# A change to a kernel

A Trainium2 kernel in Tile for eight cores. Each change is traced through the code before it is run; then its result is given, and at the end why.

## The inputs

From the reference program:

~~~python
D_MODEL = 1024
BATCH = 1
SEQ = 1024
DEPTH = 2
N_MIXERS = 2
N_HEADS = 16
HEAD_DIM = D_MODEL // N_HEADS
Q_BLOCK = 128
SSM_GROUP = 16
N_GROUPS = D_MODEL // SSM_GROUP
SSM_STATE = 64
D_FF = 4 * D_MODEL
DT_MIN = 0.001
DT_MAX = 0.1
EPS = 1e-6
N_ATTN_LAYERS = (DEPTH + 1) // 2
N_SSM_LAYERS = DEPTH // 2
kernel_name = "fox_s5_interleaved_hybrid"
_drawn_inputs = setup_float32
def setup_float32(seed: int = 0) -> dict:
    key = jax.random.key(0)
    ks = jax.random.split(key, 20)
    D, H, G, P, C = D_MODEL, N_HEADS, N_GROUPS, SSM_STATE, SSM_GROUP
    nA, nS = N_ATTN_LAYERS, N_SSM_LAYERS
    nrm = jax.random.normal
    x = nrm(ks[0], (BATCH, SEQ, D), jnp.float32)
    norm_mix_g = 1.0 + 0.02 * nrm(ks[1], (DEPTH, D), jnp.float32)
    norm_mlp_g = 1.0 + 0.02 * nrm(ks[2], (DEPTH, D), jnp.float32)
    attn_w_in = nrm(ks[3], (nA, D, 3 * D + H), jnp.float32) * D ** -0.5
    attn_b_f = jax.random.uniform(ks[4], (nA, H), jnp.float32, 1.0, 6.0)
    attn_q_g = 1.0 + 0.02 * nrm(ks[5], (nA, HEAD_DIM), jnp.float32)
    attn_k_g = 1.0 + 0.02 * nrm(ks[6], (nA, HEAD_DIM), jnp.float32)
    attn_w_out = nrm(ks[7], (nA, D, D), jnp.float32) * D ** -0.5
    ssm_w_in = nrm(ks[8], (nS, D, D), jnp.float32) * D ** -0.5
    ssm_a_re = -0.5 * (1.0 + 0.02 * nrm(ks[9], (nS, G, P), jnp.float32))
    ssm_a_im = jnp.broadcast_to(jnp.pi * jnp.arange(P, dtype=jnp.float32), (nS, G, P))
    ssm_b_re = nrm(ks[10], (nS, G, P, C), jnp.float32) * (2.0 * C) ** -0.5
    ssm_b_im = nrm(ks[11], (nS, G, P, C), jnp.float32) * (2.0 * C) ** -0.5
    ssm_c_re = nrm(ks[12], (nS, G, C, P), jnp.float32) * (2.0 * P) ** -0.5
    ssm_c_im = nrm(ks[13], (nS, G, C, P), jnp.float32) * (2.0 * P) ** -0.5
    ssm_log_dt = jax.random.uniform(ks[14], (nS, G), jnp.float32,
                                    math.log(DT_MIN), math.log(DT_MAX))
    ssm_d = nrm(ks[15], (nS, D), jnp.float32)
    ssm_w_glu = nrm(ks[16], (nS, D, 2 * D), jnp.float32) * D ** -0.5
    mlp_w1 = nrm(ks[17], (DEPTH, D, D_FF), jnp.float32) * D ** -0.5
    mlp_w2 = nrm(ks[18], (DEPTH, D_FF, D), jnp.float32) * D_FF ** -0.5
    return {"x": x, "norm_mix_g": norm_mix_g, "norm_mlp_g": norm_mlp_g,
            "attn_w_in": attn_w_in, "attn_b_f": attn_b_f, "attn_q_g": attn_q_g,
            "attn_k_g": attn_k_g, "attn_w_out": attn_w_out,
            "ssm_w_in": ssm_w_in, "ssm_a_re": ssm_a_re, "ssm_a_im": ssm_a_im,
            "ssm_b_re": ssm_b_re, "ssm_b_im": ssm_b_im, "ssm_c_re": ssm_c_re,
            "ssm_c_im": ssm_c_im, "ssm_log_dt": ssm_log_dt, "ssm_d": ssm_d,
            "ssm_w_glu": ssm_w_glu, "mlp_w1": mlp_w1, "mlp_w2": mlp_w2}
def setup_float32(seed=0):
    import zlib
    import numpy as np
    out = dict(_drawn_inputs(seed))
    spreads = {}
    factors = {'norm_mix_g': 4.603,
     'attn_q_g': 8.0,
     'attn_k_g': 8.0,
     'ssm_a_re': 64.0,
     'ssm_a_im': 27.104,
     'ssm_b_re': 35.448,
     'ssm_b_im': 38.448,
     'ssm_c_re': 37.176,
     'ssm_c_im': 39.352,
     'ssm_log_dt': 33.6,
     'norm_mlp_g': 6.731}
    for name, (base, spread) in spreads.items():
        noise = np.random.default_rng([zlib.crc32(name.encode()), seed]).standard_normal(out[name].shape)
        drawn = base * np.exp(spread * noise) if base else spread * noise
        out[name] = __import__('jax').numpy.asarray(drawn.astype(out[name].dtype))
    for name, factor in factors.items():
        out[name] = (out[name] * factor).astype(out[name].dtype)
    return out
def setup_inputs():
    return {k: jnp.asarray(v).astype(jnp.bfloat16) for k, v in setup_float32(0).items()}
~~~

## The kernel

This version passes the check below. Parts that the changes do not touch are left out, as marked.

~~~python
import math
import concourse.bass as bass
from concourse import mybir
from concourse.masks import make_identity
ALL = [list(range(8))]
F32 = mybir.dt.float32
BF = mybir.dt.bfloat16
FP16 = mybir.dt.float16
ACT = mybir.ActivationFunctionType
OP = mybir.AluOpType
AX = mybir.AxisListType
CORES = ("core_a", "core_b", "hbm")
PC = ((0, 1), (1, 1), (2, 2), (4, 2), (6, 2))
KP = [(q, k - k0) for q, (k0, n) in enumerate(PC) for k in range(k0, k0 + n)]
P = 128
D = 1024
S = 1024
KT = 8
HD = 64
L = 16
NCH = S // L
EPS = 1e-6
EARLY = 2
TWO_PI = 2.0 * math.pi
C1 = 6.28125
C2 = TWO_PI - 6.28125
MAGIC = 12582912.0
PI_CLAMP = 3.1415925
MASK = -1.0e30
# ... lines 30 to 43 left out
def kernel(tc, ins, outs):
    nc = tc.nc
    V, A, T, G = nc.vector, nc.scalar, nc.tensor, nc.gpsimd
    out = outs[0]
    from contextlib import ExitStack
    with ExitStack() as st:
        st.enter_context(tc.manual_schedule())
        cst = st.enter_context(tc.tile_pool(name="cst", bufs=1))
        wp = st.enter_context(tc.tile_pool(name="wp", bufs=1))
        wk = st.enter_context(tc.tile_pool(name="wk", bufs=2))
        big = st.enter_context(tc.tile_pool(name="big", bufs=1))
        at_st = ExitStack()
        at = at_st.enter_context(tc.tile_pool(name="at", bufs=1))
        ps_st = ExitStack()
        psp = ps_st.enter_context(tc.tile_pool(name="psp", bufs=2, space=bass.MemoryType.PSUM))
        prn = [0]
        def pr_at(b, dt=F32):
            return psp.tile([P, 512 if dt == F32 else 1024], dt, tag=f"p{b}", name="psr", bufs=1, offset=2048 * b)
        def pr(dt=F32):
            prn[0] += 1
            return pr_at((prn[0] - 1) % 8, dt)
        def pt2(dt=F32):
            return psp.tile([P, 1024 if dt == F32 else 2048], dt, tag="c", name="psc", offset=4096)
        def pta(dt=F32):
            return psp.tile([P, 512 if dt == F32 else 1024], dt, tag="a", name="psa", offset=0)
        def ptb(dt=F32):
            return psp.tile([P, 512 if dt == F32 else 1024], dt, tag="b", name="psb", offset=12288)
        idf = cst.tile([P, P], F32, name="idf")
        make_identity(nc, idf[:])
        idh = cst.tile([P, P], FP16, name="idh")
        V.tensor_copy(idh[:], idf[:])
        idb = cst.tile([P, P], BF, name="idb")
        V.tensor_copy(idb[:], idf[:])
        mhalf = cst.tile([P, 8], F32, name="mhalf")
        G.memset(mhalf[:], -0.5)
        wz = cst.tile([P, 512], BF, name="wz")
        G.memset(wz[:], 0.0)
        def warm(n, bank, cols=512):
            t = bank()
            for _ in range(n):
                T.matmul(t[:, 0:cols], lhsT=wz[:, 0:P], rhs=wz[:, 0:cols], start=True, stop=True)
        hT = [at.tile([P, 8, n, P], FP16, name=f"hT{q}") for q, (k0, n) in enumerate(PC)]
        ag_st = ExitStack()
        ccx = ag_st.enter_context(tc.collective(replica_groups=ALL, shared_outs=[h[:] for h in hT], sems=len(PC)))
        xo = big.tile([P, D], BF, name="xo", tag="res", bufs=3)
        nc.sync.dma_start(out=xo[:], in_=ins["x"][0])
        gg = cst.tile([32, P], BF, name="gg")
# ... lines 91 to 94 left out
        wq = at.tile([P, KT, 386], BF, name="wq")
        qkg = cst.tile([P, 2], BF, name="qkg")
        bfb = cst.tile([P, 2], BF, name="bfb")
        def wq_load(segs, h):
            for s in segs:
                nc.sync.dma_start(
                    out=wq[:, 4 * h:4 * h + 4, s * P:(s + 1) * P],
                    in_=win[:, 4 * h:4 * h + 4, bass.ds(pid * P + s * D, P)]
                )
# ... lines 104 to 108 left out
        def qk_small():
            with nc.allow_non_contiguous_dma(reason="small parameters"):
                nc.sync.dma_start(out=bfb[:], in_=ins["attn_b_f"][0].partition_broadcast(P))
                for hh in range(2):
                    nc.sync.dma_start(out=qkg[hh * 64:hh * 64 + 64, 0:1], in_=ins["attn_q_g"].rearrange("o d -> d o"))
                    nc.sync.dma_start(out=qkg[hh * 64:hh * 64 + 64, 1:2], in_=ins["attn_k_g"].rearrange("o d -> d o"))
        pa_ = cst.tile([P, 3, 4], BF, name="pa_")
        Bb = cst.tile([P, 2, 4, 16], BF, name="Bb")
        Cn = cst.tile([P, 2, 2, 64], BF, name="Cn")
        dv = cst.tile([P, 1], BF, name="dv")
        def load16(src, name, after=None):
            t = wp.tile([P, 8, D], BF, name=name, tag="w16", bufs=5)
            if after is not None:
                G.tensor_copy(t[0:1, 0, 0:1], after[0:1].rearrange("p a b c -> p (a b c)")[:, 0:1] if len(after.shape) == 4
                              else after[0:1, 0, 0:1])
            nc.sync.dma_start(out=t[:], in_=src)
            return t
        def rows(w):
            return w.rearrange("(k p) c -> p k c", p=P)
        def load_w1(l, after=None):
            t = wp.tile([P, KT, 512], BF, name=f"w1_{l}", tag="w1")
            if after is not None:
                G.tensor_copy(t[0:1, 0, 0:1], after[0:1, 0, 0:1])
            nc.sync.dma_start(out=t[:], in_=rows(ins["mlp_w1"][l]))
            return t
        w2v = [ins["mlp_w2"][l].rearrange("(r f p) c -> p f r c", p=P, f=4) for l in range(2)]
        def small_loads():
            with nc.allow_non_contiguous_dma(reason="small parameters"):
                nc.sync.dma_start(out=dv[:], in_=ins["ssm_d"].rearrange("o d -> d o"))
                for g2 in range(2):
# ... lines 139 to 141 left out
                    nc.sync.dma_start(out=pa_[hs, 2, :],
                                        in_=ins["ssm_log_dt"][0].rearrange("(q g) -> g q", g=2)[g2].partition_broadcast(64))
                    for ri, nm_ in enumerate(("ssm_b_re", "ssm_b_im")):
                        nc.sync.dma_start(out=Bb[hs, ri], in_=ins[nm_][0].rearrange("(q g) p c -> g p q c", g=2)[g2])
                for ri, nm_ in enumerate(("ssm_c_re", "ssm_c_im")):
                    for dup in range(2):
                        nc.sync.dma_start(out=Cn[:, ri, dup, :], in_=ins[nm_][0].rearrange("g c p -> (g c) p"))
        gall = cst.tile([P, 4, KT], F32, name="gall")
        gmf, glf = gall[:, 0:2, :], gall[:, 2:4, :]
        scv = cst.tile([P, 2], F32, name="scv")
        def rstd(ss, n, m, name):
            t = wk.tile([P, m], F32, name=name + "a", tag="rs_a%d" % m, bufs=4)
            G.tensor_scalar(out=t[:], in0=ss, scalar1=1.0 / n, scalar2=EPS, op0=OP.mult, op1=OP.add)
            r = wk.tile([P, m], F32, name=name + "b", tag="rs_b%d" % m, bufs=4)
            G.tensor_tensor(out=r[:], in0=t[:], in1=mhalf[:, 0:m], op=OP.pow)
            return r
# ... lines 158 to 162 left out
        dum = cst.tile([P, 2], F32, name="dum")
        A.activation(out=dum[:, 0:1], in_=mhalf[:, 0:1], func=ACT.Softplus)
        junk = wk.tile([P, D], BF, name="junk", bufs=1)
        ss0 = wk.tile([P, 1], F32, name="ss0")
        A.activation(out=junk[:], in_=xo[:], func=ACT.Square, accum_out=ss0[:])
        r0 = rstd(ss0[:], D, 1, "r0")
        xn = at.tile([P, D], FP16, name="xn")
        hq = []
# ... lines 171 to 173 left out
        for q, (k0, n) in enumerate(PC):
# ... lines 175 to 178 left out
            dst = at.tile([P, n, P], FP16, name=f"hq{q}")
            V.tensor_tensor(out=dst[:], in0=tp[:, 0:n * P].rearrange("p (k t) -> p k t", k=n),
                            in1=gmf[:, 0, k0:k0 + n].unsqueeze(2).to_broadcast([P, n, P]), op=OP.mult)
            hq.append(dst)
            if q == 1:
# ... lines 184 to 191 left out
        w03 = wp.tile([P, 8, D], BF, name="w2_0_3", tag="w16", bufs=5)
        w2[0].append(w03)
        for q in range(len(PC)):
            inc = ccx.remote_dma_broadcast_einops(hT[q][:], hq[q][:], remote_sem=ccx.sems[q],
                                                  repeat="R p k t -> S p R k t")
            ccx.wait_inc(ccx.sems[q], inc, acquire=[hT[q][:]])
        ag_st.close()
        one1 = cst.tile([P, 1], F32, name="one1")
        G.memset(one1[:], 1.0)
        tri = cst.tile([P, P], F32, name="tri")
# ... lines 202 to 204 left out
        ones = cst.tile([P, P], F32, name="ones")
        G.memset(ones[:], 1.0)
        mkq = cst.tile([P, P], BF, name="mkq")
# ... lines 208 to 210 left out
        qT = [at.tile([66, S], FP16, name="qT0"), at.tile([P, S], FP16, name="qT1")]
        kT = [at.tile([66, S], FP16, name="kT0"), at.tile([P, S], FP16, name="kT1")]
        AR = [slice(64, 66), slice(0, 2)]
        A0 = [slice(64, 65), slice(0, 1)]
        G.memset(qT[1][0:64, :], 0.0)
        G.memset(kT[1][0:64, :], 0.0)
        for hh in range(2):
            G.memset(qT[hh][AR[hh], :], 1.0)
            G.memset(qT[hh][A0[hh], :], 64.0)
        bm = cst.tile([P, 4, 32], F32, name="bm")
        G.memset(bm[:], 1.0)
# ... lines 222 to 226 left out
        NA = (L + 1) * 4
        NR = 4 * NCH
        io = cst.tile([P, L + 1], F32, name="io")
        G.iota(io[:], pattern=[[1, L + 1]], base=0, channel_multiplier=0, allow_small_or_imprecise_dtypes=True)
        ion = cst.tile([P, NCH], F32, name="ion")
        G.iota(ion[:], pattern=[[1, NCH]], base=0, channel_multiplier=0, allow_small_or_imprecise_dtypes=True)
        vv = at.tile([P, 8, 2, HD + 1], BF, name="vv")
        G.memset(vv[:, :, :, HD:HD + 1], 1.0)
        ka = at.tile([P, 8, 2, 2], FP16, name="ka")
        snd = big.tile([P, 8, P], BF, name="snd", tag="snd")
        fb = at.tile([P, 8, 2], F32, name="fb")
        V.tensor_scalar(out=scv[:, 0:1], in0=qkg[:, 0:1], scalar1=0.125, scalar2=None, op0=OP.mult)
        V.tensor_copy(scv[:, 1:2], qkg[:, 1:2])
        sc = {}
        def sm(name, n=4):
            sc[name] = cst.tile([P, n], F32, name="s_" + name)
            return sc[name][:]
        def tt(o, a, b, op):
            V.tensor_tensor(out=o, in0=a, in1=b, op=op)
        def ts(o, a, s1, op0, s2=None, op1=OP.bypass):
            if s2 is None:
                V.tensor_scalar(out=o, in0=a, scalar1=s1, scalar2=None, op0=op0)
            else:
                V.tensor_scalar(out=o, in0=a, scalar1=s1, scalar2=s2, op0=op0, op1=op1)
        def stt(o, a, s, b, op0, op1):
            V.scalar_tensor_tensor(out=o, in0=a, scalar=s, in1=b, op0=op0, op1=op1)
        def gtt(o, a, b, op):
            G.tensor_tensor(out=o, in0=a, in1=b, op=op)
        def gts(o, a, s1, op0, s2=None, op1=OP.bypass):
            if s2 is None:
                G.tensor_scalar(out=o, in0=a, scalar1=s1, scalar2=None, op0=op0)
            else:
                G.tensor_scalar(out=o, in0=a, scalar1=s1, scalar2=s2, op0=op0, op1=op1)
        def reduce_angle(o, a, tmp):
            gts(tmp, a, 1.0 / TWO_PI, OP.mult, MAGIC, OP.add)
            gts(tmp, tmp, -MAGIC, OP.add)
            gts(o, tmp, -C1, OP.mult)
            gtt(o, o, a, OP.add)
            gts(tmp, tmp, -C2, OP.mult)
            gtt(o, o, tmp, OP.add)
            gts(o, o, PI_CLAMP, OP.min, -PI_CLAMP, OP.max)
        ang = cst.tile([P, NA + NR], F32, name="ang")
        angt = cst.tile([P, NA + NR], F32, name="angt")
        angr = cst.tile([P, NA + NR], F32, name="angr")
        mg = cst.tile([P, L + 1, 4], F32, name="mg")
        rx = cst.tile([P, L + 1, 4], F32, name="rx")
        mone = cst.tile([P, 4], F32, name="mone")
        are, aim, ldt, dt = sm("are"), sm("aim"), sm("ldt"), sm("dt")
        xx, th, thr, tmp4, tnh, phi, phr = (sm(n_) for n_ in ("xx", "th", "thr", "tmp4", "tnh", "phi", "phr"))
        em1, mag, den, rden, t1, t2 = (sm(n_) for n_ in ("em1", "mag", "den", "rden", "t1", "t2"))
        def prep_a():
            G.memset(mone[:], -1.0)
            G.tensor_copy(are, pa_[:, 0, :])
            G.tensor_copy(aim, pa_[:, 1, :])
            A.activation(out=dt, in_=pa_[:, 2, :], func=ACT.Exp)
            gtt(t1, are, are, OP.mult)
            gtt(t2, aim, aim, OP.mult)
            gtt(den, t1, t2, OP.add)
            gtt(rden, den, mone[:], OP.pow)
            gtt(xx, dt, are, OP.mult)
            gtt(th, dt, aim, OP.mult)
            A.activation(out=tnh, in_=xx, func=ACT.Tanh, scale=0.5)
            gtt(rx[:], io[:].unsqueeze(2).to_broadcast([P, L + 1, 4]), xx.unsqueeze(1).to_broadcast([P, L + 1, 4]), OP.mult)
            A.activation(out=mg[:], in_=rx[:], func=ACT.Exp)
            reduce_angle(thr, th, tmp4)
            gts(phi, thr, float(L), OP.mult)
            reduce_angle(phr, phi, tmp4)
            gts(t1, tnh, -1.0, OP.mult, 1.0, OP.add)
            gtt(t2, t1, mone[:], OP.pow)
            gts(em1, tnh, 2.0, OP.mult)
            gtt(em1, em1, t2, OP.mult)
            gts(mag, em1, 1.0, OP.add)
            gtt(ang[:, 0:NA].rearrange("p (r q) -> p r q", q=4), io[:].unsqueeze(2).to_broadcast([P, L + 1, 4]),
                thr.unsqueeze(1).to_broadcast([P, L + 1, 4]), OP.mult)
            gtt(ang[:, NA:].rearrange("p (q n) -> p q n", q=4), phr.unsqueeze(2).to_broadcast([P, 4, NCH]),
                ion[:].unsqueeze(1).to_broadcast([P, 4, NCH]), OP.mult)
            reduce_angle(angr[:], ang[:], angt[:])
        qns = {}
        pqs = [None] * 8
        s4s, r4s = {}, {}
        def proj(i, k, n=384):
            q, kk = KP[k]
            T.matmul(pqs[i][:, 0:n], lhsT=hT[q][:, i, kk, :], rhs=wq[:, k, 0:n], start=k == 0, stop=k == KT - 1)
        def fbias(i):
            V.tensor_tensor(out=fb[:, i, :], in0=pqs[i][:, 384:386], in1=bfb[:], op=OP.add)
        def fmm():
            pf = pr_at(7)
            for i in range(6, 8):
                for k in range(KT):
                    T.matmul(pf[:, 2 * i:2 * i + 2], lhsT=hT[KP[k][0]][:, i, KP[k][1], :], rhs=wq[:, k, 384:386],
                             start=k == 0, stop=k == KT - 1)
            V.tensor_tensor(out=fb[:, 6:8, :], in0=pf[:, 12:16].rearrange("p (i h) -> p i h", h=2),
                            in1=bfb[:].unsqueeze(1).to_broadcast([P, 2, 2]), op=OP.add)
        def stats(i):
            sq = at.tile([P, 4, HD], F32, name="sq", bufs=2)
            A.activation(out=sq[:], in_=pqs[i][:, 0:256].rearrange("p (a d) -> p a d", a=4), func=ACT.Square)
            if i // 2 not in s4s:
                s4s[i // 2] = wk.tile([P, 2, 4], F32, name="s4", bufs=4)
            V.tensor_reduce(out=s4s[i // 2][:, i % 2], in_=sq[:], axis=AX.X, op=OP.add)
        def rqk(g):
            r4s[g] = rstd(s4s[g][:].rearrange("p a b -> p (a b)"), HD, 8, "rqk")
        def vcopy(i):
            A.copy(vv[:, i, :, 0:HD], pqs[i][:, 256:384].rearrange("p (a d) -> p a d", a=2))
        def norm(i):
            qn = at.tile([P, 4, HD], FP16, name="qn", bufs=4)
            qns[i] = qn
            V.tensor_tensor(out=qn[:], in0=pqs[i][:, 0:256].rearrange("p (a d) -> p a d", a=4),
                            in1=r4s[i // 2][:, 4 * (i % 2):4 * (i % 2) + 4].unsqueeze(2).to_broadcast([P, 4, HD]), op=OP.mult)
        def qkt(g):
            tsl = slice(2 * g * P, (2 * g + 2) * P)
            for a, dst in ((0, qT), (1, kT)):
                pk = pta(FP16) if g else pr_at(2 + a, FP16)
                for j in range(2):
                    T.transpose(pk[:, j * P:(j + 1) * P],
                                qns[2 * g + j][:, 2 * a:2 * a + 2, :].rearrange("p a d -> p (a d)"), idh[:])
                for hh in range(2):
                    rw = slice(64 * hh, 64 * hh + 64)
                    src = pk[rw, 0:256]
                    if a == 0:
                        V.tensor_scalar(out=dst[hh][rw, tsl], in0=src, scalar1=scv[rw, a:a + 1], scalar2=None,
                                        op0=OP.mult)
                    else:
                        A.activation(out=dst[hh][rw, tsl], in_=src, func=ACT.Copy, scale=scv[rw, a:a + 1])
        lf = at.tile([P, 2, 8], F32, name="lf")
        accp = at.tile([P, 2, 9], F32, name="accp")
        def gate1():
            A.activation(out=lf[:].rearrange("p h i -> p i h"), in_=fb[:], func=ACT.Softplus, scale=-1.0)
            V.memset(accp[:, :, 0:1], 0.0)
            for hh in range(2):
                V.tensor_tensor_scan(out=accp[:, hh, 1:9], data0=ones[:, 0:8], data1=lf[:, hh, :], initial=0.0,
                                     op0=OP.mult, op1=OP.add)
        def gate2():
            pc = pr_at(7)
            pcv = pc[:, 0:16].rearrange("p (h i) -> p h i", h=2)
            T.matmul(pcv, lhsT=tri[:], rhs=lf[:], start=True, stop=False)
            T.matmul(pcv, lhsT=ones[:], rhs=accp[:, :, 0:8], start=False, stop=True)
            pci = pc[:, 0:16].rearrange("p (h i) -> p i h", h=2)
            V.tensor_scalar(out=ka[:, :, :, 0], in0=pci, scalar1=1.0 / 64, scalar2=None, op0=OP.mult)
            V.scalar_tensor_tensor(out=ka[:, :, :, 1], in0=ka[:, :, :, 0], scalar=-64.0, in1=pci, op0=OP.mult,
                                   op1=OP.add)
        def gate3(i0, i1):
            pk = pr_at(7, FP16)
            for hh in range(2):
                for i in range(i0, i1):
                    T.transpose(pk[AR[hh], i * P:(i + 1) * P], ka[:, i, hh, :], idh[:])
            def out_(hh):
                A.copy(kT[hh][AR[hh], i0 * P:i1 * P], pk[AR[hh], i0 * P:i1 * P])
            return out_
        s1s, Ps, sums, pos = {}, {}, {}, {}
        ORDER = (0, 1, 2, 3, 7, 6, 5, 4)
        def scores(u):
            i, hh = ORDER[u // 2], u % 2
            sl = slice(i * P, (i + 1) * P)
            n = (i + 1) * P
            s1 = pr_at(2 + u) if u < 2 else pt2()
            for c0 in range(0, n, 512):
                c1 = min(n, c0 + 512)
                last = c1 == n
                T.matmul(s1[:, c0:c1], lhsT=qT[hh][:, sl], rhs=kT[hh][:, c0:c1], start=True, stop=not last)
                if last:
                    T.matmul(s1[:, n - P:n], lhsT=idb[:], rhs=mkq[:], start=False, stop=True)
            nm = wk.tile([P, 1], F32, name="nm", bufs=4)
            V.tensor_reduce(out=nm[:], in_=s1[:, 0:n], axis=AX.X, op=OP.max, negate=True)
            s1s[u] = (s1, nm, n)
        def expo(u):
            s1, nm, n = s1s.pop(u)
            Pm = at.tile([P, S], BF, name="Pm", bufs=3)
            A.activation(out=Pm[:, 0:n], in_=s1[:, 0:n], func=ACT.Exp, bias=nm[:])
            Ps[u] = Pm
        def ptrans(u):
            i, hh = ORDER[u // 2], u % 2
            tp = pta(BF)
            for j in range(i + 1):
                T.transpose(tp[:, j * P:(j + 1) * P], Ps[u][:, j * P:(j + 1) * P], idb[:])
            PT = at.tile([P, S], BF, name="PT", bufs=3)
            (V.tensor_copy if hh == 0 or u >= 13 else A.copy)(PT[:, 0:(i + 1) * P], tp[:, 0:(i + 1) * P])
            Ps[u] = PT
        def pv(u):
            i, hh = ORDER[u // 2], u % 2
            if hh == 0:
                pos[i] = ptb()
            po = pos[i]
            for j in range(i + 1):
                T.matmul(po[:, hh * 65:(hh + 1) * 65], lhsT=Ps[u][:, j * P:(j + 1) * P], rhs=vv[:, j, hh, :],
                         start=j == 0, stop=j == i)
            if hh == 1:
                pov = po[:, 0:130].rearrange("p (h d) -> p h d", h=2)
                rec = wk.tile([P, 2, 1], F32, name="rec")
                V.reciprocal(out=rec[:], in_=pov[:, :, HD:HD + 1])
                on = wk.tile([P, 2, HD], BF, name="on")
                V.tensor_tensor(out=on[:], in0=pov[:, :, 0:HD], in1=rec[:].to_broadcast([P, 2, HD]), op=OP.mult)
                sums[i] = on
        def otr(t):
            i = ORDER[t]
            pot = ptb(BF)
            T.transpose(pot[:, 0:P], sums[i][:].rearrange("p h d -> p (h d)"), idb[:])
            A.copy(snd[:, i, :], pot[:, 0:P])
        def step(s):
            if s < 16:
                scores(s)
            if 0 <= s - 2 < 16:
                ptrans(s - 2)
            if s < 16:
                expo(s)
            if 0 <= s - 3 < 16:
                pv(s - 3)
            if s >= 5 and s % 2 == 1 and (s - 5) // 2 < 8:
                otr((s - 5) // 2)
        def projq(q, tiles):
            for i in tiles:
                for k in range(PC[q][0], sum(PC[q])):
                    proj(i, k, 386 if i < 6 else 384)
        warm(4, pr)
        for i, b in enumerate((2, 3, 0, 1, 4, 5)):
            pqs[i] = pr_at(b)
        for q in range(4):
            projq(q, range(6))
        projq(4, (0, 1))
        stats(0)
        stats(1)
        rqk(0)
        projq(4, (2, 3))
        stats(2)
        stats(3)
        rqk(1)
        for i in range(4):
            fbias(i)
        projq(4, (4, 5))
        fmm()
        fbias(4)
        fbias(5)
        gate1()
        stats(4)
        stats(5)
        rqk(2)
        pqs[7] = pr_at(6)
        for q in range(3):
            projq(q, (7,))
        gate2()
        for q in range(3, 5):
            projq(q, (7,))
        vcopy(0)
        vcopy(1)
        A.activation(out=dum[:, 1:2], in_=one1[:], func=ACT.Exp)
        gate_a = gate3(0, 2)
        gate_a(0)
        gate_a(1)
        norm(0)
        norm(1)
        qkt(0)
        gate_b = gate3(2, 8)
        norm(2)
        norm(3)
        vcopy(2)
        vcopy(3)
        gate_b(0)
        step(0)
        qkt(1)
        gate_b(1)
        step(1)
        norm(4)
        norm(5)
        stats(7)
        pqs[6] = pr_at(7)
        for q in range(5):
            projq(q, (6,))
        vcopy(4)
        vcopy(5)
        vcopy(7)
        step(2)
        qkt(2)
        stats(6)
        rqk(3)
        vcopy(6)
        step(3)
        norm(6)
        norm(7)
        qkt(3)
        for s in range(4, 7):
            step(s)
        prep_a()
        for s in range(7, 20):
            step(s)
        def alltoall(dst, src, behind=None):
            with tc.collective(replica_groups=ALL, shared_outs=[dst], sems=1) as cc:
                (recv,) = cc.sems
                inc = cc.remote_dma_broadcast_einops(dst, src, remote_sem=recv, rearrange="R p S t -> S p R t")
                if behind:
                    behind()
                cc.wait_inc(recv, inc, acquire=[dst])
        def half(w, l, f, h, after):
            G.tensor_copy(w[0:1, 4 * h, 0:1], after)
            nc.sync.dma_start(out=w[:, 4 * h:4 * h + 4, :], in_=w2v[l][:, f, 4 * h:4 * h + 4, :])
        oT = big.tile([P, 8, P], BF, name="oT", tag="za")
        alltoall(oT[:], snd[:], lambda: half(w03, 0, 3, 0, idb[0:1, 0:1]))
        warm(4, pt2)
        ps_st.close()
        ps8 = st.enter_context(tc.tile_pool(name="ps8", bufs=8, space=bass.MemoryType.PSUM))
        def pb(dt=F32):
            return ps8.tile([P, 512 if dt == F32 else 1024], dt, tag="p", name="psb")
        at_st.close()
        sp = st.enter_context(tc.tile_pool(name="sp", bufs=1, reuse_waits="tile"))
        sn = sp.tile([P, NA + NR], F32, name="sn")
        cs = sp.tile([P, NA + NR], F32, name="cs")
        c1m = sp.tile([P, NA + NR], F32, name="c1m")
        A.activation(out=cs[:], in_=angr[:], func=ACT.Sin, scale=0.5)
        A.activation(out=sn[:], in_=angr[:], func=ACT.Sin)
        def tquarter(src, g, k0, n, name, pt):
            dst = big.tile([P, n, P], BF, name=name, tag=f"xT{k0}")
            tp = pt[:, 256:512].bitcast(BF)
            for k in range(n):
                c0 = (k0 + k) * P
                T.transpose(tp[:, k * P:(k + 1) * P], src[:, c0:c0 + P], idb[:])
            V.tensor_tensor(out=dst[:], in0=tp[:, 0:n * P].rearrange("p (k t) -> p k t", k=n),
                            in1=g[:, k0:k0 + n].unsqueeze(2).to_broadcast([P, n, P]), op=OP.mult)
            return dst
        def mlp(l, piece, xin, after_ag):
            np_ = len(PC)
            gat = [big.tile([P, 8, n, P], BF, name=f"gat{l}_{q}", tag=f"gat{q}") for q, (k0, n) in enumerate(PC)]
            accs, pts, xT = {}, {}, {}
            def mm(f, c, k):
                q, kk = KP[k]
                if (f, c) not in accs:
                    accs[f, c] = pb()
                T.matmul(accs[f, c][:], lhsT=w1[l][:, k, f * P:(f + 1) * P],
                         rhs=gat[q][:, 4 * c:4 * c + 4, kk, :], start=k == 0, stop=k == KT - 1)
            def tq(q):
                k0, n = PC[q]
                xT[q] = tquarter(xin, glf[:, l, :], k0, n, f"xT{l}_{q}", pts[q])
            with tc.collective(replica_groups=ALL, shared_outs=[g[:] for g in gat], sems=np_) as cc:
                for q in range(np_ + 1):
                    if q < np_:
                        pts[q] = piece(P * PC[q][0], P * PC[q][1])
                    if 1 <= q < np_:
                        tq(q - 1)
                def bcast(q):
                    inc = cc.remote_dma_broadcast_einops(gat[q][:], xT[q][:], remote_sem=cc.sems[q],
                                                         repeat="R p k t -> S p R k t")
                    cc.wait_inc(cc.sems[q], inc, acquire=[gat[q][:]])
# ... lines 566 to 572 left out
            junk = wk.tile([P, D], BF, name="junk", bufs=1)
            ss = wk.tile([P, 1], F32, name="ssm")
            A.activation(out=junk[:], in_=xin[:], func=ACT.Square, accum_out=ss[:])
            ms = wk.tile([P, 1], F32, name="msm")
            V.tensor_scalar(out=ms[:], in0=ss[:], scalar1=1.0 / D, scalar2=EPS, op0=OP.mult, op1=OP.add)
            r2 = wk.tile([P, 1], F32, name="r2m")
            V.reciprocal(out=r2[:], in_=ms[:])
# ... lines 580 to 585 left out
            aT = big.tile([P, 4, S], BF, name=f"aT{l}", tag="aT")
            aR = [big.tile([P, 8, P], BF, name=f"aR{l}_{f}", tag=f"aR{f}") for f in range(4)]
            for f in range(4):
                for c in range(2):
                    for k in range(4, 8):
                        mm(f, c, k)
                    rl = wk.tile([P, 512], BF, name="rl", bufs=4)
# ... lines 593 to 603 left out
        def mlp2(l, aR, ps, c0, c1, f):
            for rr in range(8):
                T.matmul(ps, lhsT=aR[f][:, rr, :], rhs=w2[l][f][:, rr, c0:c1],
                         start=f == 0 and rr == 0, stop=f == 3 and rr == 7)
        x2 = big.tile([P, D], BF, name="x2", tag="res", bufs=3)
        x3 = big.tile([P, D], BF, name="x3", tag="res", bufs=3)
        def piece0(c0, w_):
            cw = slice(c0, c0 + w_)
            pt = pb()
            for k in range(KT):
                T.matmul(pt[:, 0:w_], lhsT=oT[:, k, :], rhs=wo[:, k, cw], start=k == 0, stop=k == KT - 1)
            V.tensor_tensor(out=x2[:, cw], in0=pt[:, 0:w_], in1=xo[:, cw], op=OP.add)
            return pt
        nre, nim, sre, sim_ = sm("nre"), sm("nim"), sm("sre"), sm("sim")
        a1 = slice(4, 8)
        PW = sp.tile([P, 2, L + 1, 4], F32, name="PW")
        sB = sp.tile([P, 2, 4, 16], F32, name="sB")
        u1 = sp.tile([P, 4, 16], F32, name="u1")
        u2 = sp.tile([P, 4, 16], F32, name="u2")
        bc = lambda a: a.unsqueeze(2).to_broadcast([P, 4, 16])
        Zz = [sp.tile([P, L, 4, 32], BF, name=f"Zz{ri}") for ri in range(2)]
        Cw = [sp.tile([P, L, 4, 32], BF, name=f"Cw{ri}") for ri in range(2)]
        q1 = sp.tile([P, L, 4, 16], F32, name="q1", tag="q1")
        q2 = sp.tile([P, L, 4, 16], F32, name="q2", tag="q2")
        def cplx(dst, pw0, src, conj_sign):
            pw = lambda ri: PW[:, ri, pw0:pw0 + L, :].unsqueeze(3).to_broadcast([P, L, 4, 16])
            sb = lambda ri: src[:, ri].unsqueeze(1).to_broadcast([P, L, 4, 16])
            for ri in range(2):
                tt(q1[:], pw(0), sb(ri), OP.mult)
                tt(q2[:], pw(1), sb(1 - ri), OP.mult)
                for g2 in range(2):
                    hs = slice(g2 * 64, g2 * 64 + 64)
                    o = dst[ri][hs, :, :, g2 * 16:(g2 + 1) * 16].rearrange("p l q c -> p (l q) c")
                    i1 = q1[hs].rearrange("p l q c -> p (l q) c")
                    i2 = q2[hs].rearrange("p l q c -> p (l q) c")
                    if ri == 0:
                        tt(o, i1, i2, OP.subtract)
                    elif conj_sign > 0:
                        tt(o, i1, i2, OP.add)
                    else:
                        stt(o, i1, -1.0, i2, OP.mult, OP.subtract)
        def ssm_prep():
            stt(c1m[:], cs[:], -2.0, cs[:], OP.mult, OP.mult)
            ts(cs[:], c1m[:], 1.0, OP.add)
            tt(PW[:, 1], mg[:], sn[:, 0:NA].rearrange("p (r q) -> p r q", q=4), OP.mult)
            tt(nre, em1, cs[:, a1], OP.mult)
            tt(nim, mag, sn[:, a1], OP.mult)
            tt(PW[:, 0], mg[:], cs[:, 0:NA].rearrange("p (r q) -> p r q", q=4), OP.mult)
            tt(nre, nre, c1m[:, a1], OP.add)
            tt(t2, nim, aim, OP.mult)
            tt(t1, nre, are, OP.mult)
            tt(thr, nim, are, OP.mult)
            tt(phr, nre, aim, OP.mult)
            tt(t1, t1, t2, OP.add)
            tt(thr, thr, phr, OP.subtract)
            tt(sre, t1, rden, OP.mult)
# ... lines 660 to 664 left out
            tt(u2[:], bc(sim_), Bb[:, 0], OP.mult)
            tt(sB[:, 1], u1[:], u2[:], OP.add)
            for t in Zz + Cw:
                G.memset(t[:], 0.0)
            cplx(Zz, 0, sB, 1)
        wi = []
        def after0(gat):
            half(w03, 0, 3, 1, gat[4][0:1, 0, 0, 0:1])
            wi.append(wp.tile([P, 8, D], BF, name="wi", tag="w16", bufs=5))
            nc.sync.dma_start(out=wi[0][:, 0:4, :], in_=rows(ins["ssm_w_in"][0])[:, 0:4, :])
            ssm_prep()
# ... lines 676 to 679 left out
        Cp = sp.tile([P, 2, 4, 16], F32, name="Cp")
        Cz = sp.tile([P, 2, 4, 32], BF, name="Cz")
# ... lines 682 to 694 left out
        RC = cs[:, NA:]
        RS = sn[:, NA:]
        dec = sp.tile([P, 2, 4, NCH], F32, name="dec")
        V.tensor_copy(dec[:], mg[:, L, :].unsqueeze(1).unsqueeze(3).to_broadcast([P, 2, 4, NCH]))
        V.memset(dec[:, :, :, 0:1], 0.0)
        cplx(Cw, 1, Cp, -1)
        ZT = sp.tile([P, 2, L, P], BF, name="ZT")
        def ztr(ri):
            for b in range(2):
                tp = pb(BF)
                for j in range(8):
                    T.transpose(tp[:, j * P:(j + 1) * P], Zz[ri][:, b * 8 + j].rearrange("p q c -> p (q c)"), idb[:])
                (A.copy if b == 0 else V.tensor_copy)(ZT[:, ri, b * 8:(b + 1) * 8, :],
                                                      tp[:].rearrange("p (j m) -> p j m", j=8))
        x3T = []
# ... lines 710 to 713 left out
        def x3_quarter(q):
            cw = slice(q * 256, q * 256 + 256)
            V.scalar_tensor_tensor(out=x3[:, cw], in0=pm[q // 2][:, (q % 2) * 256:(q % 2) * 256 + 256],
                                   scalar=r20[:], in1=x2[:, cw], op0=OP.mult, op1=OP.add)
        def x3t(q):
            x3T.append(tquarter(x3, gmf[:, 1, :], 2 * q, 2, f"x3T{q}", pb()))
        def last0(c, r0, r1):
            for rr in range(r0, r1):
                T.matmul(pm[c][:], lhsT=aR0[3][:, rr, :], rhs=w2[0][3][:, rr, c * 512:(c + 1) * 512],
                         start=False, stop=rr == 7)
# ... lines 724 to 730 left out
        junk = wk.tile([P, D], BF, name="junk", bufs=1)
        ss3 = wk.tile([P, 2], F32, name="ss3")
        A.activation(out=junk[:, 0:512], in_=x3[:, 0:512], func=ACT.Square, accum_out=ss3[:, 0:1])
        x3_quarter(2)
        x3_quarter(3)
        A.activation(out=junk[:, 512:D], in_=x3[:, 512:D], func=ACT.Square, accum_out=ss3[:, 1:2])
        s3 = wk.tile([P, 1], F32, name="s3")
        G.tensor_tensor(out=s3[:], in0=ss3[:, 0:1], in1=ss3[:, 1:2], op=OP.add)
        r3 = rstd(s3[:], D, 1, "r3")
        dg = sp.tile([P, P], F32, name="dg")
        A.activation(out=dg[:], in_=idf[:], func=ACT.Copy, scale=r3[:])
        pu = [pb(), pb()]
        def umm(s_, k0, k1):
            for k in range(k0, k1):
                T.matmul(pu[s_ // 4][:, (s_ % 4) * P:(s_ % 4 + 1) * P], lhsT=wi[0][:, k, s_ * P:(s_ + 1) * P],
                         rhs=x3T[k // 2][:, k % 2, :], start=k == 0 and s_ % 4 == 0, stop=k == KT - 1,
                         skip_group_check=True)
        for s_ in range(4):
# ... lines 749 to 757 left out
        rb = sp.tile([P, P], F32, name="rb")
        A.copy(rb[:], prb[:, 0:P])
        for s_ in range(5, 8):
            umm(s_, 4, 8)
        us = big.tile([P, 8, P], BF, name="us", tag="snd")
        for s0, s1_ in ((0, 4), (4, 6), (6, 8)):
            V.tensor_tensor(out=us[:, s0:s1_, :],
                            in0=pu[s0 // 4][:, (s0 % 4) * P:(s0 % 4 + s1_ - s0) * P].rearrange("p (s t) -> p s t", t=P),
                            in1=rb[:].unsqueeze(1).to_broadcast([P, s1_ - s0, P]), op=OP.mult)
        ua = big.tile([P, 8, P], BF, name="ua", tag="rcv")
        alltoall(ua[:], us[:])
        ztr(0)
        ztr(1)
        KTp = sp.tile([P, L, P], BF, name="KTp")
        dvf = sp.tile([P, 1], F32, name="dvf")
        V.tensor_copy(dvf[:], dv[:])
        def taps(b):
            pk = pb()
            for j in range(4):
                for ri in range(2):
                    T.matmul(pk[:, j * P:(j + 1) * P], lhsT=Zz[ri][:, b * 4 + j].rearrange("p q c -> p (q c)"),
                             rhs=Cz[:, ri].rearrange("p q c -> p (q c)"), start=ri == 0, stop=ri == 1)
            return pk
        def taps_out(b, pk):
            tt(KTp[:, b * 4:(b + 1) * 4, :], pk[:].rearrange("p (j m) -> p j m", j=4),
               bmf.unsqueeze(1).to_broadcast([P, 4, P]), OP.mult)
            if b == 0:
                stt(KTp[:, 0, :], idf[:], dvf[:], KTp[:, 0, :], OP.mult, OP.add)
        for b in range(2):
            taps_out(b, taps(b))
        w2[1] = [load16(w2v[1][:, 0], "w2_1_0", after=ua)]
        w21 = wp.tile([P, 8, D], BF, name="w2_1_1", tag="w16", bufs=5)
# ... lines 790 to 793 left out
        Vs = sp.tile([P, 2, 4, NCH], F32, name="Vs", tag="q2")
        T1 = sp.tile([P, 2, 4 * NCH], F32, name="T1")
        T2 = sp.tile([P, 2, 4 * NCH], F32, name="T2")
        T3 = sp.tile([P, 2, 2, 2 * NCH], F32, name="T3")
        X = sp.tile([P, 2, 4, NCH + 1], BF, name="X")
        G.memset(X[:, :, :, 0:1], 0.0)
        py = [pb(), pb()]
        pyv = [t[:].rearrange("p (l n) -> p l n", l=L // 2) for t in py]
        def vmm(q):
            pv_ = pb()
            rows = slice(32 * q, 32 * q + 32)
            for ri in range(2):
                for r in range(L):
                    T.matmul(pv_[:, ri * NCH:(ri + 1) * NCH], lhsT=ZT[rows, ri, L - 1 - r, :], rhs=uv[rows, r, :],
                             start=r == 0, stop=r == L - 1, tile_position=(32 * q, 0))
            A.copy(Vs[:, :, q, :], pv_[:, 0:2 * NCH].rearrange("p (a n) -> p a n", a=2))
        def conv(t):
            for bk in range(2):
                lo, hi = max(t, 8 * bk), 8 * bk + 8
                if lo >= hi:
                    continue
                T.matmul(pyv[bk][:, lo - 8 * bk:hi - 8 * bk, :], lhsT=KTp[:, t, :], rhs=uv[:, lo - t:hi - t, :], start=t == 0, stop=False,
                         skip_group_check=True)
        def rotate(h):
# ... lines 818 to 820 left out
            a_, b_ = T1[:, :, hs], T2[:, :, hs]
            tt(a_, Vs[:, :, 2 * h:2 * h + 2, :].rearrange("p a q n -> p a (q n)"), rc.unsqueeze(1).to_broadcast([P, 2, H2]), OP.mult)
            tt(b_[:, 0], v(1), rs, OP.mult)
            tt(b_[:, 1], v(0), rs, OP.mult)
            tt(a_[:, 0], a_[:, 0], b_[:, 0], OP.add)
            tt(a_[:, 1], a_[:, 1], b_[:, 1], OP.subtract)
            for a in range(2):
                V.tensor_tensor_scan(out=T3[:, h, a], data0=dec[:, 0, 2 * h:2 * h + 2, :].rearrange("p q n -> p (q n)"),
                                     data1=a_[:, a], initial=0.0, op0=OP.mult, op1=OP.add)
            tt(a_, T3[:, h], rc.unsqueeze(1).to_broadcast([P, 2, H2]), OP.mult)
            tt(b_, T3[:, h], rs.unsqueeze(1).to_broadcast([P, 2, H2]), OP.mult)
            v4 = lambda t, a: t[:, a].rearrange("p (q n) -> p q n", q=2)
            tt(X[:, 0, 2 * h:2 * h + 2, 1:], v4(a_, 0), v4(b_, 1), OP.subtract)
            tt(X[:, 1, 2 * h:2 * h + 2, 1:], v4(a_, 1), v4(b_, 0), OP.add)
        def carry(h):
            for r in range(L):
                for ri in range(2):
                    for q in (2 * h, 2 * h + 1):
                        T.matmul(pyv[r // 8][32 * q:32 * q + 32, r % 8, :], lhsT=Cw[ri][:, r, q, :], rhs=X[:, ri, q, 0:NCH], start=False,
                                 stop=h == 1 and q == 3 and r % 8 == 7 and ri == 1, skip_group_check=True,
                                 tile_position=(0, 32 * q))
        vmm(0)
# ... lines 843 to 854 left out
        zs = big.tile([P, 8, P], BF, name="zs", tag="snd")
# ... lines 856 to 858 left out
        za = big.tile([P, 8, P], BF, name="za", tag="za")
# ... lines 860 to 862 left out
        x4 = big.tile([P, D], BF, name="x4", tag="res", bufs=3)
        sg = sp.tile([P, D], F32, name="sg", tag="q1")
        gv = sp.tile([P, D], BF, name="gv", tag="T1")
        def piece1(c0, w_):
            cw = slice(c0, c0 + w_)
            pgv = [pb(), pb()]
            for w__, o in ((wga, 0), (wgb, 1)):
                for k in range(KT):
                    T.matmul(pgv[o][:, 0:w_], lhsT=za[:, k, :], rhs=w__[:, k, cw], start=k == 0, stop=k == KT - 1)
            A.activation(out=sg[:, cw], in_=pgv[0][:, 0:w_], func=ACT.Sigmoid)
            tt(gv[:, cw], pgv[1][:, 0:w_], sg[:, cw], OP.mult)
            tt(x4[:, cw], gv[:, cw], x3[:, cw], OP.add)
            return pgv[1]
        PIECES = ((0, 256), (256, 256), (512, 256), (768, 128), (896, 128))
        def finish1(aR, r2):
            x5 = big.tile([P, D], BF, name="x5", tag="res", bufs=3)
            fin = [big.tile([P, 8, 256], BF, name=f"fin{c}", tag="aT" if c == 3 else f"gat{c + 2}") for c in range(4)]
# ... lines 880 to 883 left out
            for c, f in order:
                c0, w_ = PIECES[c]
                mlp2(1, aR, pms[c][:, 0:w_], c0, c0 + w_, f)
                if f == 3:
                    V.scalar_tensor_tensor(out=x5[:, c0:c0 + w_], in0=pms[c][:, 0:w_], scalar=r2[:],
                                           in1=x4[:, c0:c0 + w_], op0=OP.mult, op1=OP.add)
            with tc.collective(replica_groups=ALL, shared_outs=[f_[:] for f_ in fin], sems=len(PIECES)) as cc:
                for c, (c0, w_) in enumerate(PIECES):
                    inc = cc.remote_dma_broadcast_einops(dsts[c], x5[:, c0:c0 + w_], remote_sem=cc.sems[c],
                                                         repeat="R p f -> S p R f")
# ... lines 894 to 900 left out
        def after1(gat):
            w22 = load16(w2v[1][:, 2], "w2_1_2", after=gat[4])
            w23 = wp.tile([P, 8, D], BF, name="w2_1_3", tag="w16", bufs=5)
            w2[1].extend([w22, w23])
            def between(f, c, aT):
                if (f, c) in ((1, 0), (2, 0), (3, 0), (3, 1)):
                    h = 2 * (f - 1 + c)
                    V.tensor_copy(w23[0:1, h, 0:1], aT[0:1, f, c * 512:c * 512 + 1])
                    nc.sync.dma_start(out=w23[:, h:h + 2, :], in_=w2v[1][:, 3, h:h + 2, :])
            return between
# ... lines 911 to 913 left out
~~~

## The check

Each version is built for the chip and then run in the instruction-level simulator with its race detector on. The run must end, and the outputs must be finite and agree with the reference within bounds. A version can fail by a data race, a semaphore race, a deadlock, NaN or inf, wrong values, a read of memory that it has not written, or a refusal by the build. The simulator fills memory that was never written with NaN and refuses most reads of bytes that still belong to an earlier tile. Tile gives a tile its slot at its first write; tiles of one tag take their slots in the order in which the code first writes them, while other ready work may be reordered; a deadlock over slots is found when the kernel is built.

## Change 1, to the kernel above

~~~diff
--- before.py
+++ after.py
@@ -320,18 +320,23 @@
         def stats(i):
             sq = at.tile([P, 4, HD], F32, name="sq", bufs=2)
             A.activation(out=sq[:], in_=pqs[i][:, 0:256].rearrange("p (a d) -> p a d", a=4), func=ACT.Square)
-            if i // 2 not in s4s:
-                s4s[i // 2] = wk.tile([P, 2, 4], F32, name="s4", bufs=4)
-            V.tensor_reduce(out=s4s[i // 2][:, i % 2], in_=sq[:], axis=AX.X, op=OP.add)
-        def rqk(g):
-            r4s[g] = rstd(s4s[g][:].rearrange("p a b -> p (a b)"), HD, 8, "rqk")
+            if i < 6 and i % 2 == 1:
+                s4s[i] = s4s[i - 1]
+            else:
+                s4s[i] = wk.tile([P, 2 if i < 6 else 1, 4], F32, name="s4", tag="s4%d" % (i < 6), bufs=4)
+            V.tensor_reduce(out=s4s[i][:, i % 2 if i < 6 else 0], in_=sq[:], axis=AX.X, op=OP.add)
+        def rqk(tiles):
+            n = len(tiles)
+            r = rstd(s4s[tiles[0]][:].rearrange("p a b -> p (a b)"), HD, 4 * n, "rqk")
+            for j, i in enumerate(tiles):
+                r4s[i] = r[:, 4 * j:4 * j + 4]
         def vcopy(i):
             A.copy(vv[:, i, :, 0:HD], pqs[i][:, 256:384].rearrange("p (a d) -> p a d", a=2))
         def norm(i):
             qn = at.tile([P, 4, HD], FP16, name="qn", bufs=4)
             qns[i] = qn
             V.tensor_tensor(out=qn[:], in0=pqs[i][:, 0:256].rearrange("p (a d) -> p a d", a=4),
-                            in1=r4s[i // 2][:, 4 * (i % 2):4 * (i % 2) + 4].unsqueeze(2).to_broadcast([P, 4, HD]), op=OP.mult)
+                            in1=r4s[i].unsqueeze(2).to_broadcast([P, 4, HD]), op=OP.mult)
         def qkt(g):
             tsl = slice(2 * g * P, (2 * g + 2) * P)
             for a, dst in ((0, qT), (1, kT)):
@@ -369,8 +374,8 @@
             for hh in range(2):
                 for i in range(i0, i1):
                     T.transpose(pk[AR[hh], i * P:(i + 1) * P], ka[:, i, hh, :], idh[:])
-            def out_(hh):
-                A.copy(kT[hh][AR[hh], i0 * P:i1 * P], pk[AR[hh], i0 * P:i1 * P])
+            def out_(hh, cp=A.copy):
+                cp(kT[hh][AR[hh], i0 * P:i1 * P], pk[AR[hh], i0 * P:i1 * P])
             return out_
         s1s, Ps, sums, pos = {}, {}, {}, {}
         ORDER = (0, 1, 2, 3, 7, 6, 5, 4)
@@ -444,11 +449,11 @@
         projq(4, (0, 1))
         stats(0)
         stats(1)
-        rqk(0)
+        rqk((0, 1))
         projq(4, (2, 3))
         stats(2)
         stats(3)
-        rqk(1)
+        rqk((2, 3))
         for i in range(4):
             fbias(i)
         projq(4, (4, 5))
@@ -458,7 +463,7 @@
         gate1()
         stats(4)
         stats(5)
-        rqk(2)
+        rqk((4, 5))
         pqs[7] = pr_at(6)
         for q in range(3):
             projq(q, (7,))
@@ -479,31 +484,35 @@
         norm(3)
         vcopy(2)
         vcopy(3)
+        stats(7)
+        rqk((7,))
         gate_b(0)
         step(0)
+        gate_b(1, V.tensor_copy)
         qkt(1)
-        gate_b(1)
+        pqs[6] = pr_at(7)
+        for q in range(3):
+            projq(q, (6,))
         step(1)
+        for q in range(3, 5):
+            projq(q, (6,))
         norm(4)
         norm(5)
-        stats(7)
-        pqs[6] = pr_at(7)
-        for q in range(5):
-            projq(q, (6,))
+        norm(7)
         vcopy(4)
         vcopy(5)
         vcopy(7)
         step(2)
+        stats(6)
+        rqk((6,))
         qkt(2)
-        stats(6)
-        rqk(3)
-        vcopy(6)
         step(3)
         norm(6)
-        norm(7)
+        vcopy(6)
+        step(4)
         qkt(3)
-        for s in range(4, 7):
-            step(s)
+        step(5)
+        step(6)
         prep_a()
         for s in range(7, 20):
             step(s)
~~~

### Trace

1. The diff, in order.
- `stats`: `s4s` is keyed per tile. Tag `s41` ([P,2,4]) serves tiles 0 to 5 in pairs, and tag `s40` ([P,1,4]) serves tiles 6 and 7.
- `rqk(tiles)`: width 4n, with per-tile slices kept in `r4s[i]`. Tags `rs_a4`/`rs_b4` are new.
- `norm`: reads `r4s[i]`.
- `gate3.out_`: the copy engine becomes a parameter.
- Calls become `rqk((0, 1))`, `rqk((2, 3))`, `rqk((4, 5))`.
- `stats(7)`, `rqk((7,))` move before `gate_b(0)`. `gate_b(1)` goes to VectorE, before `qkt(1)`. `pqs[6]` (bank 7) opens before `step(1)`, its matmuls split q 0-2 and q 3-4 around it.
- `norm(7)` moves before `step(2)`. `stats(6)` and `rqk((6,))` precede `qkt(2)`. `vcopy(6)` follows `step(3)`, and `step(4)` precedes `qkt(3)`.

2. Do the new keys and shapes agree? For i=0, `i < 6 and i % 2 == 1` is false, so a [P,2,4] tile is made and column 0 is written. For i=1, `s4s[1] = s4s[0]` and column 1 is written. `rqk((0, 1))` then flattens to [P,8] with n=2 and m=8; `r4s[0] = r[:, 0:4]` and `r4s[1] = r[:, 4:8]`, the same columns as the old `4 * (i % 2)`. Middle trip i=5: `s4s[5] = s4s[4]`, column 1. Last trips i=7 and i=6: a [P,1,4] tile, index 0 (the conditional parses as `(i % 2) if i < 6 else 0`), flattened to [P,4] with m=4; `mhalf[:, 0:4]` lies inside its eight columns. `norm` expands a [P,4] slice to [P,4,64], matching `in0`. Every width matches, and both halves of each pair are written before the `rqk` that reads them.

3. Can the small tags run out of slots? `s41` is made three times and `s40` twice, against four buffers each; `rs_a8`/`rs_b8` are used three times by these calls, `rs_a4`/`rs_b4` twice. No reuse is forced among them. The SBUF growth is a few hundred bytes per partition, too small for a sum.

4. Is `stats(7)` early enough to read unwritten PSUM? `pqs[7] = pr_at(6)` receives q 0-2 and then q 3-4 before `vcopy(0)`, so k runs 0 to 7 with `stop` at 7 ahead of the new `stats(7)` in the code. The ScalarE Square depends on those matmuls, and Tile orders that dependency. `sq` has two buffers, each consumed by the reduce that follows it.

5. Is the VectorE form of `gate_b(1)` legal? It becomes `V.tensor_copy(kT[1][0:2, 256:1024], pk[0:2, 256:1024])`: an FP16 read of PSUM and an FP16 write to SBUF, one tensor input. The Trainium skill's PSUM page allows VectorE to read any dtype there at its element alignment, and the 4-byte rule concerns writes into PSUM. `gate_b(0)` on ScalarE reads partitions 64:66 of the same bank 7. Could these collide? They touch different quadrants, and Tile serializes two engines on one bank of a tensor in any case. The bytes were written by the `gate3(2, 8)` transposes. Columns 256 and up of `kT[1]` are first read by `scores(3)`? There i=ORDER[1]=1, n=256, so columns 0:256 only; `scores(5)` is first, well after the copy.

6. Does `pqs[6]` take bank 7 too soon? The previous p7 tile is the `gate3(2, 8)` result, whose last reader is now `gate_b(1, V.tensor_copy)`, written before `pqs[6] = pr_at(7)`. VectorE's queue ahead of that copy holds `norm(2)`, `norm(3)`, the stats(7) reduce and the scores(0) max, whose TensorE producers are all queued ahead of the tile-6 matmuls. No cycle arises between TensorE and VectorE.

7. Does splitting the tile-6 group around `step(1)` spoil it? The group starts at k=0, runs k 0 to 3 (q=0,1,2 cover k 0, 1, 2-3), then `scores(1)` issues `start=True`, then k 4 to 7 follow. The skill's PSUM page says a first matmul clears written bits only over its own 2 KiB bank and quadrants. `scores(1)` uses `pr_at(3)`, bank 3; `step(1)` issues no `ptrans` or `pv`. Bank 7's bits survive, so the sum continues.

8. Banks of the later tiles:
- `qkt(1)` takes `pta`, banks 0 and 1, formerly `pqs[2]` and `pqs[3]`; their `stats`, `fbias`, `norm` and `vcopy` all come earlier.
- `scores(2)` and `scores(3)` take the two `pt2` slots, banks 2-3 and 4-5. The readers are `expo(0)`, `expo(1)`, and `norm`/`vcopy` of 4 and 5, all earlier.
- `pv(0)` in `step(3)` takes `ptb`, bank 6 or 7. For bank 6, `norm(7)` and `vcopy(7)` now precede it. If bank 7 came first, TensorE would wait for `norm(6)` and `vcopy(6)`. Could those wait on `pv(0)`? They need `rqk((6,))` and bank 7's finished sum. The queued work ahead of them is the scores(3) max, the `ptrans(1)` copy and `expo(3)`, which depend on TensorE work issued before `pv(0)`. No loop either way.
- `pv(2)` at `step(5)` takes another `ptb`, after `norm(6)` and `vcopy(6)`.

9. Do the `qn` slots deadlock? The first-write order is 0,1,2,3,4,5,7,6 with four buffers. Tile 4 reuses 0's slot and 5 reuses 1's, freed by `qkt(0)`. Tile 7 reuses 2's and 6 reuses 3's, freed by `qkt(1)`, which stands before `step(1)` and so before `norm(7)`. `qkt(3)` finds 6 and 7 through `qns[2 * g + j]`, so the changed order does not swap them.

10. Does any score or `pv` read before its data under the new order? `scores(4)`, now before `qkt(3)`, has i=2 and reads q columns 256:384 and k columns 0:384, supplied by `qkt(0)`, `qkt(1)` and the gate copies. `scores(8)` has i=7 and needs columns to 1024, after `qkt(3)`. `pv(1)` needs only `vv` tile 0; tiles 6 and 7 are first needed by `pv(8)`, long after `vcopy(6)`. The `pta` order is now ptrans(2), then two qkt(3) tiles; each is drained by copies written beside it. `qkt(3)` waits for `norm(6)`, which is queued before step(4)'s VectorE work and needs none of it.

11. Neighbours: no wait was deleted by hand, since the moved calls carry tracked dependencies. GpSimd's new `rstd` calls read SBUF only, and the `pow` inputs are tiles written by `G.tensor_scalar` and `G.memset`. The left-out lines are outside these hunks.

12. Weighing: no step left a fault. The riskiest new access is the early claim of bank 7 by `pqs[6]`, closed by `gate_b(1, V.tensor_copy)` standing ahead of it; the next is the open accumulation across `step(1)`, closed by `pr_at(2 + u)` giving bank 3. The forecast is that the version runs to the end with the same values.

Verdict before the run: it passes the check (chance of passing: 93 in 100).

### Result

The version passed the check.

## Why change 1 passed

A near version deadlocked:

~~~text
concourse.bass_interp.DeadlockException: Deadlock detected!
Tile psb_570 (needed by I-571, InstMatmult from kernel.py::410) is waiting for a slot of tag 'b' of pool 'psp' (bufs=2); live tiles on the bytes of that tag's free slots: psr_429, psr_505.
If tiles on the same bytes must be live at the same time, give one of them other bytes, for example with offset= or a larger ring window.
Core 0, ins I-575, InstMatmult from kernel.py::385 deadlocked waiting for instruction I-571, InstMatmult from kernel.py::410 to start in instruction I-575
Core 0, ins I-576, InstMatmult from kernel.py::387 deadlocked waiting for instruction I-575, InstMatmult from kernel.py::385 to start in instruction I-576
[cut]
~~~

From that version to this one (the hunks that bear on the fault; 3 others are left out):

~~~diff
--- before.py
+++ after.py
@@ -321,9 +321,14 @@
             sq = at.tile([P, 4, HD], F32, name="sq", bufs=2)
             A.activation(out=sq[:], in_=pqs[i][:, 0:256].rearrange("p (a d) -> p a d", a=4), func=ACT.Square)
-            if i // 2 not in s4s:
-                s4s[i // 2] = wk.tile([P, 2, 4], F32, name="s4", bufs=4)
-            V.tensor_reduce(out=s4s[i // 2][:, i % 2], in_=sq[:], axis=AX.X, op=OP.add)
-        def rqk(g):
-            r4s[g] = rstd(s4s[g][:].rearrange("p a b -> p (a b)"), HD, 8, "rqk")
+            if i < 6 and i % 2 == 1:
+                s4s[i] = s4s[i - 1]
+            else:
+                s4s[i] = wk.tile([P, 2 if i < 6 else 1, 4], F32, name="s4", tag="s4%d" % (i < 6), bufs=4)
+            V.tensor_reduce(out=s4s[i][:, i % 2 if i < 6 else 0], in_=sq[:], axis=AX.X, op=OP.add)
+        def rqk(tiles):
+            n = len(tiles)
+            r = rstd(s4s[tiles[0]][:].rearrange("p a b -> p (a b)"), HD, 4 * n, "rqk")
+            for j, i in enumerate(tiles):
+                r4s[i] = r[:, 4 * j:4 * j + 4]
         def vcopy(i):
             A.copy(vv[:, i, :, 0:HD], pqs[i][:, 256:384].rearrange("p (a d) -> p a d", a=2))
@@ -480,4 +485,6 @@
         vcopy(2)
         vcopy(3)
+        stats(7)
+        rqk((7,))
         gate_b(0)
         step(0)
@@ -492,19 +499,18 @@
         norm(4)
         norm(5)
-        stats(7)
+        norm(7)
         vcopy(4)
         vcopy(5)
+        vcopy(7)
         step(2)
         stats(6)
-        rqk(3)
+        rqk((6,))
         qkt(2)
         step(3)
-        vcopy(7)
+        norm(6)
         vcopy(6)
         step(4)
-        norm(6)
-        norm(7)
+        qkt(3)
         step(5)
-        qkt(3)
         step(6)
         prep_a()
~~~

The change could most easily have broken at the slots of `ptb`, banks 6 and 7. `pqs[7] = pr_at(6)` and `pqs[6] = pr_at(7)` occupy both until their last readers have run, and `pv(0)`, in `step(3)`, writes the first `ptb` tile. One of them must be free without help from any TensorE work queued behind `pv(0)`.

Here `norm(7)` and `vcopy(7)` stand before `step(2)`, so bank 6 is released ahead of `pv(0)`. `norm(7)` can stand there because `stats(7)` and `rqk((7,))` come early and `r4s[7]` no longer shares an `rstd` with tile 6. `norm(6)` and `vcopy(6)` stand before `step(4)`, so the second `ptb` tile, taken by `pv(2)` in `step(5)`, has bank 7.

In the near version `norm(6)` and `norm(7)` stood after `step(4)`. The message says that psb_570, needed by I-571, waits for tag 'b', with psr_429 and psr_505 live. Counted from the hunk headers, line 410 is the matmul of `pv` and line 385 the first matmul of `scores`; the only `pr_at` tiles of banks 6 and 7 not yet released there are `pqs[7]` and `pqs[6]`. I-575, the first matmul of `scores(4)`, waits for I-571, that of `pv(0)`, to start. The maximum over those scores is queued on VectorE ahead of both norms, so neither bank could be released.

The rule comes from the message: a tile cannot start while live tiles hold the bytes of every free slot of its tag.

On a chip. No chip run of this version is shown, and a pass in the simulator leaves that open.

The trace in hindsight. Step 8 decided the case: for the first `ptb` tile "norm(7) and vcopy(7) now precede it", and `pv(2)` comes "after norm(6) and vcopy(6)". The near version's message confirms that those banks were the danger. Step 12 instead names the early claim of bank 7 and the accumulation left open across `step(1)` as the riskiest accesses. Both are closed correctly, by `gate_b(1, V.tensor_copy)` and by bank 3, but neither is where the near version broke. The result settles, for the simulator, that the release order has no cycle and that the split sum of tile 6 keeps its values. No step rested on left-out lines.

To carry over. When reads of PSUM tiles are moved among pipelined steps on in-order queues, list the last readers of every bank that a later tag will take. At least one bank must be released by instructions queued ahead of any work that depends on the matmul waiting for it.
